# A change to a kernel

A Trainium2 kernel in raw Bass. Each change is traced through the code before it is run; then its result is given, and at the end why.

## The inputs

From the reference program:

~~~python
D_MODEL = 1024
BATCH = 1
SEQ = 256
DEPTH = 2
MLA_HEADS = 8
MLA_NOPE = 64
MLA_ROPE = 32
MLA_V = 64
MLA_QK = MLA_NOPE + MLA_ROPE
MLA_Q_RANK = 256
MLA_KV_RANK = 128
ROPE_THETA = 10000.0
Q_BLOCK = 128
MOBA_HEADS = 8
MOBA_HEAD_DIM = 64
MOBA_W = MOBA_HEADS * MOBA_HEAD_DIM
MOBA_BLOCK = 256
MOBA_TOPK = 3
MOBA_Q_CHUNK = 16
S5_GROUP = 16
S5_GROUPS = D_MODEL // S5_GROUP
S5_STATE = 64
S5_CHUNK = 128
DT_MIN = 1e-3
DT_MAX = 1e-1
D_FF = 4 * D_MODEL
EPS = 1e-6
N_EVEN = (DEPTH + 1) // 2
N_ODD = DEPTH // 2
IN_SIZES = [MLA_Q_RANK, MLA_KV_RANK, MLA_ROPE, MOBA_W, MOBA_W, MOBA_W]
IN_COLS = sum(IN_SIZES)
IN_SPLITS = [int(v) for v in np.cumsum(IN_SIZES)[:-1]]
MIX_WIDTH = MLA_HEADS * MLA_V + MOBA_W
DEPTH_2 = 1
D_MIX = D_MODEL
CONV_CH = D_MIX // 2
CONV_GROUPS = 8
CONV_K = 3
N_HEADS = 8
N_KV_HEADS = 2
HEAD_DIM = 64
ATTN_WIDTH = N_HEADS * HEAD_DIM
KV_WIDTH = N_KV_HEADS * HEAD_DIM
IN_WIDTH = 3 * CONV_CH + ATTN_WIDTH + 2 * KV_WIDTH
WINDOW = 128
BLOCK = 128
def setup_inputs(seed=0):
    out = dict(first_inputs(seed))
    for name, value in second_inputs(seed + 1).items():
        if name != "x":
            out[name + "_2"] = value
    return out
def setup_inputs(seed=0):
    import zlib
    import numpy as np
    out = dict(_drawn_inputs(seed))
    spreads = {}
    factors = {'mix_norm_g': 5.642,
     'g_cq': 8.0,
     'g_ckv': 8.0,
     'g_qn_mla': 8.0,
     'g_kn_mla': 8.0,
     'g_qn_moba': 8.0,
     'g_kn_moba': 8.0,
     'lam_re': 64.0,
     'lam_im': 30.368,
     'log_dt': 34.544,
     'b_re': 40.392,
     'b_im': 41.152,
     'c_re': 42.0,
     'c_im': 40.736,
     'b_ada_2': 3.953,
     'norm1_g_2': 2.674,
     'q_norm_g_2': 8.0,
     'k_norm_g_2': 8.0,
     'sinks_2': 200.0,
     'rel_bias_2': 11.591,
     'conv_out_g_2': 102.439,
     'attn_out_g_2': 100.492,
     'norm2_g_2': 30.16,
     'ffn_norm_g': 4.872,
     'peer_wq_2': 3.788,
     'peer_keys_2': 3.868,
     'peer_u_2': 4.853,
     'peer_v_2': 3.876}
    for name, (base, spread) in spreads.items():
        noise = np.random.default_rng([zlib.crc32(name.encode()), seed]).standard_normal(out[name].shape)
        drawn = base * np.exp(spread * noise) if base else spread * noise
        out[name] = jnp.asarray(drawn.astype(out[name].dtype))
    for name, factor in factors.items():
        out[name] = (out[name] * factor).astype(out[name].dtype)
    return out
~~~

## The kernel

This version passes the check below. Parts that the changes do not touch are left out, as marked.

~~~python
import math
from contextlib import ExitStack
import concourse.bass as bass
from concourse import mybir
import numpy as np
ALU = mybir.AluOpType
ACT = mybir.ActivationFunctionType
AX = mybir.AxisListType
F32 = mybir.dt.float32
F32R = mybir.dt.float32r
U32 = mybir.dt.uint32
I32 = mybir.dt.int32
NEG = -1.0e30
EPS = 1e-6
UNIT = 1024
NRAW = 4
CUT = 512
NHL = 4
AHEAD = 3
NGA = 84
OFF_X = 0
OFF_RING = 32768
OFF_XR = OFF_RING + NRAW * UNIT
OFF_GB = OFF_XR + 2048
OFF_HN = OFF_GB + 2048
OFF_SM = OFF_HN + 2048
def small_layout():
    cols = [("ident", 128), ("cmask", 128), ("iota", 128), ("bones", 128), ("ones", 128),
            ("cos", 32), ("sin", 32), ("hpar", 2), ("iota16", 16),
            ("mixg", 16), ("ffng", 16), ("n1g", 8), ("n2g", 8), ("gcq", 2), ("gckv", 1),
            ("gqmla", 1), ("gkmla", 1), ("gqmoba", 1), ("gkmoba", 1), ("qng", 1), ("kng", 1),
            ("c", 8), ("bada", 32), ("convw", 12), ("convg", 4), ("attng", 4), ("dskip", 8),
# ... lines 33 to 38 left out
SML, SMN = small_layout()
OFF_ST = OFF_SM + SMN
NST = 420
OFF_SCR = OFF_ST + NST
WORDS = OFF_SCR + 512
class Line:
    def __init__(self, eng, sem):
        self.eng, self.sem, self.n, self.todo, self.seen = eng, sem, 0, [], {}
        self.prev = None
    def wait(self, *after):
        for tok in after:
            if tok is None:
                continue
            if isinstance(tok, list):
                self.wait(*tok)
                continue
            sem, val = tok
            if self.seen.get(id(sem), 0) < val:
                self.seen[id(sem)] = val
                self.todo.append(lambda s=sem, v=val: self.eng.wait_ge(s, v))
    def __call__(self, fn, *after, inc=True):
        self.wait(*after)
        if inc:
            self.n += 1
            self.todo.append(lambda: fn(self.eng).then_inc(self.sem, 1))
            self.prev = (self.sem, self.n)
            return self.prev
        self.todo.append(lambda: fn(self.eng))
        return None
    def dma(self, fn, sem, *after):
        self.wait(*after)
        self.todo.append(lambda: fn(self.eng).then_inc(sem, 16))
    def run(self):
        for t in self.todo:
            t()
def build(nc, T, out):
    ctx = ExitStack()
    with ctx:
        ar = ctx.enter_context(nc.sbuf_tensor("arena", [128, WORDS], F32))
        hth = ctx.enter_context(nc.sbuf_tensor("act_hi", [128, 2048], F32R))
        htl = ctx.enter_context(nc.sbuf_tensor("act_lo", [128, 2048], F32R))
        wh = ctx.enter_context(nc.sbuf_tensor("w_hi", [128, NHL * CUT], F32R))
        wl = ctx.enter_context(nc.sbuf_tensor("w_lo", [128, NHL * CUT], F32R))
        ps = [ctx.enter_context(nc.psum_tensor(f"ps{i}", [128, 512], F32)) for i in range(8)]
        sem = lambda n: ctx.enter_context(nc.semaphore(n))
        P = Line(nc.tensor, sem("pe_done"))
        D = Line(nc.vector, sem("dve_done"))
        A = Line(nc.scalar, sem("act_done"))
        G = Line(nc.gpsimd, sem("pool_done"))
        ring_sem = [sem(f"ring{i}") for i in range(NRAW)]
        in_sem = sem("inputs")
# ... lines 90 to 95 stand in the diff
            for d in dims:
                n *= d
            ap = ar[p0:p1, off:off + n]
            if len(dims) == 2:
                ap = ap.rearrange("p (a b) -> p a b", a=dims[0])
            elif len(dims) == 3:
                ap = ap.rearrange("p (a b c) -> p a b c", a=dims[0], b=dims[1])
            return ap
        def sm(name, p1=128):
            o, n = SML[name]
            return ar[0:p1, OFF_SM + o:OFF_SM + o + n]
        def B(ap, shape):
            return ap.to_broadcast(list(shape))
        def bank(i, *dims, off=0):
            n = 1
            for d in dims:
                n *= d
            ap = ps[i][:, off:off + n]
            if len(dims) == 2:
                ap = ap.rearrange("p (a b) -> p a b", a=dims[0])
            elif len(dims) == 3:
                ap = ap.rearrange("p (a b c) -> p a b c", a=dims[0], b=dims[1])
            return ap
        fr = [[] for _ in range(8)]
        st_at = [0]
        def stat(n):
            assert st_at[0] + n <= NST - 32
            o = OFF_ST + st_at[0]
            st_at[0] += n
            return o
        plan = []
        for j, n in enumerate((512, 512, 512, 416)):
            plan += [("w_in", T[f"w_in{j}"][u], 2 * n, 2) for u in range(4)]
        plan += [("w_o", T["w_o"][u], UNIT, 2) for u in range(8)]
        for layer in range(2):
            ff = [("w_ff1", T["w_ff1"][layer, u], UNIT, 2) for u in range(32)]
            ff += [("w_ff2", T["w_ff2"][layer, u], UNIT, 2) for u in range(32)]
            plan += ff
            if layer == 0:
                plan += [("w_glu", T["w_glu"][u], UNIT, 2) for u in range(16)]
        plan += [("w_qkv", T["w_qkv0"][u], UNIT, 2) for u in range(4)]
        plan += [("w_qkv", T["w_qkv1"][u], 512, 2) for u in range(4)]
        plan += [("w_conv", T["w_conv"][u], UNIT, 2) for u in range(12)]
        plan += [("w_out", T["w_out"][u], UNIT, 2) for u in range(8)]
        plan += [("peer_wq", T["peer_wq"][u], UNIT, 2) for u in range(16)]
        plan += [("keys", T["keys"][u], UNIT, 0) for u in range(2)]
        plan += [("peer_u", T["peer_u"][u], UNIT, 2) for u in range(128)]
        plan += [("peer_v", T["peer_v"][u], UNIT, 2) for u in range(128)]
        raw_free = {}
        cuts = [(i, c) for i, x in enumerate(plan) for c in range(x[3])]
        hl_ready, hl_free = {}, {}
        at = dict(plan=0, made=0, taken=0)
        def raw(i):
            o = OFF_RING + (i % NRAW) * UNIT
            return ar[:, o:o + plan[i][2]], (ring_sem[i % NRAW], 16 * (i // NRAW + 1))
        def cut_weights(n):
# ... lines 152 to 156 left out
            free = hl_free.get(n - NHL)
            hi, lo = wh[:, o:o + w], wl[:, o:o + w]
            A(act(hi, src, ACT.Copy), landed, free)
            D(tt(lo, src, hi.bitcast(F32), ALU.subtract), A.prev, free)
            raw_free[i] = [D.prev]
            hl_ready[n] = [A.prev, D.prev]
        def take(name):
# ... lines 164 to 169 left out
            while at["made"] <= min(n + AHEAD, len(cuts) - 1):
# ... lines 171 to 181 left out
        def mms(lst, after=()):
            tok = None
            for k, (o, l, r, s, e) in enumerate(lst):
                tok = P(lambda eng, o=o, l=l, r=r, s=s, e=e: eng.matmul(o, l, r, start=s, stop=e),
                        *(after if k == 0 else ()), inc=(k == len(lst) - 1))
            return tok
        def p3(o, l, r, s, e):
            return [(o, l[0], r[0], s, False), (o, l[0], r[1], False, False), (o, l[1], r[0], False, e)]
        def tps(lst, after=()):
            tok = None
            for k, (o, i, idn) in enumerate(lst):
                tok = P(lambda eng, o=o, i=i, idn=idn: eng.transpose(o, i, idn),
                        *(after if k == 0 else ()), inc=(k == len(lst) - 1))
            return tok
        ident = sm("ident")
        xr = V(OFF_XR, 2, 1024)
        HH = hth[:, :].rearrange("p (a b) -> p a b", a=8)
        HL = htl[:, :].rearrange("p (a b) -> p a b", a=8)
# ... lines 200 to 205 left out
        def tt(o, a, b, op):
            return lambda e: e.tensor_tensor(o, a, b, op)
        def ts(o, a, s1, s2, op0, op1=None):
            if op1 is None:
# ... lines 210 to 213 left out
        def act(o, a, f, **k):
            return lambda e: e.activation(o, a, f, **k)
        def cp(o, a):
            return lambda e: e.tensor_copy(o, a)
        def rstd(ss, n, dst, *after):
            D(ts(dst, ss, 1.0 / n, EPS, ALU.mult, ALU.add), *after)
# ... lines 220 to 255 stand in the diff
                    D(tt(dst, dst, B(h.unsqueeze(2), [128, 4, 128]), ALU.add), D.prev)
                if cut:
                    A(act(HH[sl], dst, ACT.Copy), D.prev, free)
                    his.append(A.prev)
                    toks.append(A.prev)
                    if n > 0:
                        low(n - 1)
                else:
# ... lines 264 to 269 stand in the diff
            for _ in gen:
                pass
            return P.prev
        def weave(main, side):
            for _ in main:
                next(side, None)
        def lin_tok_steps(name, n, lhs, ready, done, b0=0):
            bks = (b0, b0 + 1)
            ready_of = ready if callable(ready) else lambda k: ready
            for k in range(8):
                h, l, ok, no = take(name)
                lst = []
                for t in range(2):
                    lst += p3(bank(bks[t], n), [x[:, k, t * 128:(t + 1) * 128] for x in lhs], (h, l), k == 0, k == 7)
                tk = mms(lst, [ok, ready_of(k)] + ([fr[bks[0]], fr[bks[1]]] if k == 0 else []))
                hl_free[no] = tk
                if k < 7:
                    yield
            for t in range(2):
                done(t, bks[t], tk)
            yield
        def lin_T(name, bk, half, ready, free=()):
            for _ in lin_T_steps(name, bk, half, ready, free):
                pass
            return P.prev
        def lin_T_steps(name, bk, half, ready, free=()):
            for c in range(2):
                h, l, ok, no = take(name)
                h, l = [x.rearrange("p (k n) -> p k n", k=4) for x in (h, l)]
                lst = []
                for kk in range(4):
# ... lines 301 to 319 stand in the diff
        pj_tok = {}
        def block(j, b0):
            n = (512, 512, 512, 416)[j]
            def done(t, bk, tk):
# ... lines 324 to 330 stand in the diff
            so = stat(4)
            s4 = ar[:, so:so + 4]
            for t in range(2):
                A(act(V(SC + 768, 256), proj[:, t, 0:256], ACT.Square, accum_out=s4[:, t:t + 1]), pj_tok[0], A.prev)
# ... lines 335 to 338 left out
            A(act(s4, s4, ACT.Sqrt), D.prev)
# ... lines 340 to 348 left out
            gc = ar[:, OFF_SM + SML["gcq"][0]:OFF_SM + SML["gcq"][0] + 3]
# ... lines 350 to 354 left out
            for t in range(2):
                D(tt(cT[:, :, t * 128:(t + 1) * 128], bank(4 + t, 4, 128)[:, 0:3, :], B(gc.unsqueeze(2), [128, 3, 128]),
# ... lines 357 to 359 left out
        for _ in block(0, 0):
            pass
        side = c_norms()
        weave(block(1, 2), side)
        for _ in side:
            pass
        qm = V(QM, 2, 768)
        kv = V(KV, 2, 1024)
        for k in range(2):
            src = V(RANK + 768 * k, 768)
            tk = mms([(bank(2 + 2 * t + hf, 384), cT[:, k, t * 128:(t + 1) * 128], src[:, 384 * hf:384 * hf + 384],
# ... lines 371 to 379 left out
        for hf in range(2):
            tk = mms([(bank(6 * t + hf, 512), cT[:, 2, t * 128:(t + 1) * 128], src[:, 512 * hf:512 * hf + 512],
# ... lines 382 to 386 left out
        cosv = sm("cos").rearrange("p (t a d) -> p t a d", t=2, a=1)
        sinv = sm("sin").rearrange("p (t a d) -> p t a d", t=2, a=1)
        rtmp = [V(SC + 2048 + 256 * m, 2, 8, 16) for m in range(4)]
        def rope(src, dst, nh, *after):
            c, s = B(cosv, [128, 2, nh, 16]), B(sinv, [128, 2, nh, 16])
            x1, x2 = src[:, :, :, 0:16], src[:, :, :, 16:32]
            m = [r[:, :, 0:nh, :] for r in rtmp]
            D(tt(m[0], x1, c, ALU.mult), *after)
            D(tt(m[1], x2, s, ALU.mult))
            D(tt(m[2], x1, s, ALU.mult))
            D(tt(m[3], x2, c, ALU.mult))
            D(tt(dst[:, :, :, 0:16], m[0], m[1], ALU.subtract), D.prev)
            return D(tt(dst[:, :, :, 16:32], m[2], m[3], ALU.add), D.prev)
# ... lines 400 to 402 left out
        def scale_heads(src, n, d, got, key, *after):
            so = stat(n)
            r = ar[:, so:so + n]
# ... lines 406 to 412 left out
            A(act(r, r, ACT.Sqrt), D.prev)
# ... lines 414 to 416 left out
            got[key] = D(tt(src, src, B(r.unsqueeze(2), [128, n, d]), ALU.mult), D.prev)
        sq_free = [None]
        def heads_T(src, nh, d, t, dst, gain, ready, got, key):
            held = None
            for b in range((nh + 3) // 4):
# ... lines 422 to 424 left out
                tk = tps([(ps[bk][0:d, k * 128:(k + 1) * 128], src[:, (4 * b + k) * d:(4 * b + k + 1) * d], ident)
                          for k in range(m)], [ready, fr[bk]])
# ... lines 427 to 437 left out
        def mla_prep():
            rope(kr4, kr4, 1, pj_tok[0], c_r[0])
            r = D.prev
            for t in range(2):
                A(act(kf4[:, t, :, 64:96], B(kr4[:, t, :, :], [128, 8, 32]), ACT.Copy), r)
# ... lines 443 to 451 left out
            for t in range(2):
                yield from heads_T(V(KF + 768 * t, 768), 8, 96, t, kt1, sm("gkmla", 96), prep["k1"], prep, "kt1")
            for t in range(2):
                yield from heads_T(V(QM + 768 * t, 768), 8, 96, t, qt1, sm("gqmla", 96), prep["q1"], prep, "qt1")
        def moba_prep():
            for which, dst, g in ((1, kt2, "gkmoba"), (0, qt2, "gqmoba")):
                for t in range(2):
# ... lines 459 to 461 left out
                    yield from heads_T(src, 8, 64, t, dst, sm(g, 64), prep[which, t], prep, "t2")
        def attention(units, ready):
            n = len(units)
            base = ATT_ST
            tok = [dict() for _ in units]
# ... lines 467 to 471 left out
            def scores(u):
                c = units[u]
                bk = u % 2
                tok[u]["s"] = mms([(bank(bk, 2, c["K"])[:, h, :], c["q"][h], c["k"][h], True, True) for h in range(2)],
                                  [ready(u), fr[bk]])
            def mask(u):
# ... lines 478 to 482 left out
                if c["bias"] is not None:
                    D(tt(sv, sp, c["bias"], ALU.add), tok[u]["s"], war)
                elif K == 128:
                    D(tt(sv, sp, B(sm("cmask").unsqueeze(1), [128, 2, 128]), ALU.add), tok[u]["s"], war)
                else:
                    D(tt(sv[:, :, 128:256], sp[:, :, 128:256], B(sm("cmask").unsqueeze(1), [128, 2, 128]), ALU.add),
# ... lines 489 to 493 left out
                if c["sink"] is not None:
# ... lines 495 to 498 left out
            def exps(u):
# ... lines 500 to 503 left out
                if units[u]["sink"] is not None:
                    A(act(SE[:, u, :], SE[:, u, :], ACT.Exp), tok[u]["m"])
                tok[u]["e"] = A.prev
            def norm(u):
                sv, dn = sbuf(u), DN[:, u, :]
                if units[u]["sink"] is not None:
# ... lines 510 to 528 left out
            def values(u):
# ... lines 530 to 533 left out
                tok[u]["o"] = mms([(ps[bk][64 * h:64 * h + 64, 0:128], c["v"][h][kb], pt[:, h * nk + kb, :],
                                    kb == 0, kb == nk - 1) for h in range(2) for kb in range(nk)],
                                  [tok[u]["pt"], fr[bk]])
            def out_copy(u):
# ... lines 538 to 543 stand in the diff
                    if 0 <= step - k < n:
                        stages[k](step - k)
# ... lines 546 to 551 stand in the diff
        for fam in range(2):
            qt, kt, d = ((qt1, kt1, 96), (qt2, kt2, 64))[fam]
            for hp in range(4):
                for t in range(2):
# ... lines 556 to 564 left out
        def att_ready(u):
            if u < 8:
                return [prep["kt1"], prep["qt1"], kv_r, got_in]
            return [prep["t2"], pj_tok[3], got_in]
        def mixer0():
            moba = moba_prep()
            steps = attention(units, att_ready)
            for step in range(8):
                next(steps)
                for _ in range(3):
                    next(moba, None)
                yield
            for _ in moba:
                pass
            yield from steps
        side = mla_prep()
        weave(block(2, 6), side)
        weave(block(3, 6), side)
        for _ in side:
            pass
        heads_banks[0] = (6, 7)
        for _ in mixer0():
# ... lines 587 to 593 stand in the diff
                    if gate is None:
                        D(tt(xs, bank(bk, 512), xs, ALU.add), tk)
                    else:
                        tmp = V(OFF_HN + 512 * t, 512)
# ... lines 598 to 604 stand in the diff
            oT_r += cut_act(HH[:, 2 * c:2 * c + 2, :], HL[:, 2 * c:2 * c + 2, :], oT[:, 2 * c:2 * c + 2, :], att, P.prev)
        x_r = mix_out("w_o", oT_r)
        EO, BO, WO, CI = 16384, 8192, 10240, 13312
        CO = stat(16)
        cond = ar[:, CO:CO + 8]
        ct2 = ar[:, CO + 8:CO + 16]
        MT = OFF_ST + NST - 32
        modT = V(MT, 4, 8)
        gb = V(OFF_GB, 2, 1024)
        def ada_setup():
            A(act(ct2, sm("c"), ACT.Exp, scale=-1.0), got_in)
            D(ts(ct2, ct2, 1.0, None, ALU.add), A.prev)
            D(lambda e: e.reciprocal(ct2, ct2), D.prev)
            D(tt(cond, ct2, sm("c"), ALU.mult), D.prev)
# ... lines 619 to 624 left out
        def ada_fetch(n, *after):
            if n < ada_at["stop"]:
                A.dma(lambda e, n=n: e.dma_start(ada_slot(n), T["w_ada"][n]), ada_sem[n % 4], ada_used.get(n - 4),
# ... lines 628 to 652 left out
        def ada_use():
            if ada_at["pending"] is None:
                return
            n, acc, tok = ada_at["pending"]
            ada_at["pending"] = None
            part, j = n // 4, n % 4
# ... lines 659 to 665 stand in the diff
                          for m in range(2)], [tok, fr[7]])
                b0 = OFF_SM + SML["bada"][0] + 8 * row + 2 * j
                D(tt(modT[:, row, 2 * j:2 * j + 2], ps[7][:, 0:2], ar[:, b0:b0 + 2], ALU.add), tk)
            fr[7] = [D.prev]
# ... lines 670 to 677 left out
        def down(name, units, src_of, ready_of, ada=False):
            nxt = None
            for q in range(4):
                hq_free[q] = P.prev
            nxt = cut_pair(src_of(0), 0, ready_of(0))
            for j in range(units // 2):
                (hi, lo), ok2 = nxt
                for m in range(2):
                    for hf in range(2):
                        h, l, ok, no = take(name)
                        lst = []
                        for t in range(2):
                            lst += p3(bank(2 + 2 * t + hf, 512), [x[:, m, t * 128:(t + 1) * 128] for x in (hi, lo)],
                                      (h, l), j == 0 and m == 0, j == units // 2 - 1 and m == 1)
                        tk = mms(lst, [ok, ok2] + (fr[2] + fr[3] + fr[4] + fr[5] if j == 0 and m == 0 else []))
                        hl_free[no] = tk
# ... lines 694 to 700 left out
        def ffn(layer, x_ready, war, ada=False, side=None):
            hr = norm_T(sm("ffng")[:, 8 * layer:8 * layer + 8], x_ready, 0)
            if ada:
                hn_free[0] = P.prev
                ada_part(ada, hn_free[0])
            aT = V(0, 32, 256)
            done = {}
            for j in range(16):
                bk = j % 2
                for m in range(2):
                    tk = lin_T("w_ff1", bk, m, hr, fr[bk] if m == 0 else ())
# ... lines 712 to 714 left out
                    if side is not None:
                        next(side, None)
                d = aT[:, 2 * j:2 * j + 2, :]
                A(act(d, bank(bk, 2, 256), ACT.Relu), tk, war, hr)
                fr[bk] = [A.prev]
                done[j] = D(tt(d, d, d, ALU.mult), A.prev)
            tk = down("w_ff2", 32, lambda j: V(512 * j, 512), lambda j: done[j], ada)
            while ada and (ada_at["n"] < ada or ada_at["pending"]):
                ada_load()
                ada_use()
            toks = []
            for t in range(2):
                for hf in range(2):
                    b = 2 + 2 * t + hf
                    xs = xr[:, t, 512 * hf:512 * (hf + 1)]
                    D(tt(xs, bank(b, 512), xs, ALU.add), tk)
                    fr[b] = [D.prev]
                toks.append(D.prev)
            return toks, tk
# ... lines 734 to 736 left out
        def s5_prep(war):
            L, LI, LT = sm("lre"), sm("lim"), sm("ldt")
# ... lines 739 to 741 left out
            A.dma(lambda e: e.dma_start(V(4096, 1024), T["b5"]), key_sem, war)
            A.dma(lambda e: e.dma_start(V(5120, 1024), T["c5"]), key_sem)
# ... lines 744 to 805 left out
            G(lambda e: e.memset(Er[:, :, 0:1], 1.0), war)
            G(lambda e: e.memset(Ei[:, :, 0:1], 0.0))
            G(cp(pr, cs), base)
            G(cp(pi, sn))
            qr, qi, q1 = row(23), row(24), row(25)
            n = 1
            while n < 256:
                for o in range(0, n, 32):
                    w = min(32, n)
                    tm = V(OFF_HN, 32, w)
                    a, b = B(pr.unsqueeze(2), [128, 32, w]), B(pi.unsqueeze(2), [128, 32, w])
                    lo, up = slice(o, o + w), slice(n + o, n + o + w)
                    G(tt(tm, Ei[:, :, lo], b, ALU.mult), G.prev)
                    G(tt(Er[:, :, up], Er[:, :, lo], a, ALU.mult))
                    G(tt(Er[:, :, up], Er[:, :, up], tm, ALU.subtract), G.prev)
                    G(tt(tm, Er[:, :, lo], b, ALU.mult), G.prev)
                    G(tt(Ei[:, :, up], Ei[:, :, lo], a, ALU.mult))
                    G(tt(Ei[:, :, up], Ei[:, :, up], tm, ALU.add), G.prev)
                G(tt(qr, pr, pr, ALU.mult))
                G(tt(q1, pi, pi, ALU.mult))
                G(tt(qi, pr, pi, ALU.mult))
                G(tt(pr, qr, q1, ALU.subtract), G.prev)
                G(tt(pi, qi, qi, ALU.add), G.prev)
                n *= 2
            S5["e"] = G.prev
# ... lines 831 to 833 left out
            hp = sm("hpar")
            for ri, dst in ((0, BTr), (1, BTi)):
                for h in range(2):
                    D(ts(dst[:, :, 64 * h:64 * h + 64], bl[:, ri, :, :], hp[:, h:h + 1], None, ALU.mult), bc_r)
# ... lines 838 to 840 left out
            crb, cib = B(cr.unsqueeze(2), [128, 32, 16]), B(ci.unsqueeze(2), [128, 32, 16])
# ... lines 842 to 849 left out
            for h in range(2):
                mask = sm("bones")[:, 64 * h:64 * h + 1]
# ... lines 852 to 856 left out
            S5["r"] = ex
        S5 = {}
        BTr, BTi = V(BO, 8, 128), V(BO + 1024, 8, 128)
        W1, W1n, W2 = V(WO, 32, 32), V(WO + 1024, 32, 32), V(WO + 2048, 32, 32)
        side = s5_prep([att, x_r[1]])
        x_r, ff_last = ffn(0, x_r, att, ada=64, side=side)
        assert next(side, None) is None and "tab" in S5
        tab_r, e_ready, r_ap = S5["tab"], S5["e"], S5["r"]
        hr = norm_T(sm("mixg")[:, 8:16], x_r, 6144, extra=e_ready, cut=False)
        hT = V(6144, 8, 256)
        def ring5(base, n, m):
            return lambda q: [V(b + 256 * k, 256) for b in [base[q % m]] for k in range(n)]
        turned = ring5([0, 1024], 4, 2)
        vbuf = ring5([2048, 2560], 2, 2)
# ... lines 871 to 875 left out
        tq = [dict() for _ in range(32)]
        def s5_in(q):
# ... lines 878 to 880 left out
            bu[q] = mms([(bank(bk, 2, 256)[:, 0, :], BTr[rows, c, :], hT[rows, c, :], True, True),
                         (bank(bk, 2, 256)[:, 1, :], BTi[rows, c, :], hT[rows, c, :], True, True)],
                        [hr, tab_r, fr[bk]])
        def s5_turn(q):
# ... lines 885 to 896 left out
            G(tt(v1, a1, a2, ALU.add), dm, tq[q - 2]["h"] if q > 1 else None)
            G(tt(v2, a3, a4, ALU.subtract))
            tq[q]["v"] = G.prev
        def s5_scan(q):
            v1, v2 = vbuf(q)
            h1, h2 = hbuf(q)
            rb = B(r_ap[:, q:q + 1], [128, 256])
# ... lines 904 to 907 left out
        def s5_back(q):
# ... lines 909 to 913 left out
            G(tt(a2, h2, ei, ALU.mult), tq[q]["h"], pe_c.get(q - 3))
            G(tt(a3, h1, ei, ALU.mult))
            tq[q]["a"] = [D.prev, G.prev]
        def s5_out(q):
# ... lines 918 to 921 left out
            pe_c[q] = mms([(yo, W1[:, q, :], a1, True, False), (yo, W1n[:, q, :], a2, False, False),
                           (yo, W2[:, q, :], a3, False, False), (yo, W2[:, q, :], a4, False, True)],
                          [tq[q]["a"], fr[yb] if j == 0 else None])
        def s5_gelu(q):
# ... lines 926 to 929 left out
            ds = sm("dskip")[:, c:c + 1]
# ... lines 931 to 934 left out
            tk = cut_act(HH[:, c, :], HL[:, c, :], g, A.prev, ff_last)
# ... lines 936 to 946 left out
        for j in range(2):
# ... lines 948 to 950 left out
            def gates(t, bk, tk, j=j):
# ... lines 952 to 955 left out
                fr[vb] = [D.prev]
                fr[bk] = [A.prev]
                xs = xr[:, t, 512 * j:512 * (j + 1)]
                D(tt(xs, xs, s, ALU.add), D.prev)
                glu_free[t] = D.prev
            lin_tok("w_glu", 512, (HH, HL), g_tok, vals, 0 if j == 0 else 4)
            tk = lin_tok("w_glu", 512, (HH, HL), g_tok, gates, 2)
        x_r, ff_last = ffn(1, [D.prev, D.prev], [tk, D.prev], ada=96)
        gs = stat(8)
        gsc = ar[:, gs:gs + 8]
        D(stt(gsc, modT[:, 1, :], 1.0, sm("n1g"), ALU.add, ALU.mult), D.prev)
        hr = norm_T(gsc, x_r, 20480, shift=modT[:, 0, :], extra=D.prev)
        WB = 16384
        A.dma(lambda e: e.dma_start(V(WB, 2048), T["wbias"]), key_sem, ff_last, x_r)
        A.dma(lambda e: e.dma_start(V(WB + 2048, 256), T["wmask"]), key_sem)
        wb_in = (key_sem, 64)
        wb = V(WB, 8, 256)
        wb_r = D(tt(wb, wb, B(V(WB + 2048, 256).unsqueeze(1), [128, 8, 256]), ALU.add), wb_in)
        pj2 = V(4096, 2, 768)
        pj2_t = []
        for j, n in enumerate((512, 256)):
# ... lines 977 to 983 stand in the diff
        cvT = V(CV, 12, 256)
        cv = lambda k: cvT[:, k, :]
        yT = V(YC, 4, 256)
        y_r = {}
        def conv_chunk(c, ready):
            cg, hh, bg = cv(3 * c), cv(3 * c + 1), cv(3 * c + 2)
            y = yT[:, c, :]
            G(tt(cg, cg, hh, ALU.mult), ready)
            D(ts(y, cg, cw[:, 2, c:c + 1], None, ALU.mult), G.prev)
            D(stt(y[:, 1:256], cg[:, 0:255], cw[:, 1, c:c + 1], y[:, 1:256], ALU.mult, ALU.add), D.prev)
            D(stt(y[:, 2:256], cg[:, 0:254], cw[:, 0, c:c + 1], y[:, 2:256], ALU.mult, ALU.add), D.prev)
            y_r[c] = G(tt(y, y, bg, ALU.mult), D.prev)
        def conv_steps():
            for j in range(6):
                bk = 6 + j % 2
                for m in range(2):
                    for _ in lin_T_steps("w_conv", bk, m, hr, fr[bk] if m == 0 else ()):
                        yield
                A(act(cvT[:, 2 * j:2 * j + 2, :], bank(bk, 2, 256), ACT.Copy), P.prev, ff_last, x_r)
                fr[bk] = [A.prev]
                ready = A.prev
                yield
                if j in (1, 2, 4, 5):
                    conv_chunk({1: 0, 2: 1, 4: 2, 5: 3}[j], ready)
# ... lines 1008 to 1011 left out
        oT2 = V(OO2, 4, 256)
        units = []
        for hp in range(4):
            for t in range(2):
# ... lines 1016 to 1018 left out
                so = OFF_SM + SML["sinks"][0] + 2 * hp
                units.append(dict(K=K, q=[qt3[0:64, h, t * 128:(t + 1) * 128] for h in hs],
                                  k=[kt3[0:64, kh, 0:K]] * 2,
                                  v=[[pj2[:, kb, 640 + 64 * kh:704 + 64 * kh] for kb in range(2)]] * 2,
                                  bias=wb[:, 2 * hp:2 * hp + 2, 128 * (1 - t):256], sink=ar[:, so:so + 2],
                                  o=oT2[:, hp, t * 128:(t + 1) * 128]))
        def window():
            sq_free[0] = [ff_last, x_r]
            for t in range(2):
                q = pj2[:, t, 0:512]
                yield from scale_heads(q.rearrange("p (a b) -> p a b", a=8), 8, 64, prep, ("q", t), pj2_t[0])
                yield
                k = pj2[:, t, 512:640]
                yield from scale_heads(k.rearrange("p (a b) -> p a b", a=2), 2, 64, prep, ("k", t), pj2_t[1])
                yield
# ... lines 1034 to 1050 stand in the diff
            D(ts(s2, bank(bk, 2, 256), 1.0, EPS, ALU.mult, ALU.add), tk)
            fr[bk] = [D.prev]
            A(act(s2, s2, ACT.Sqrt), D.prev)
            rooted = A.prev
            yield
            D(lambda e: e.reciprocal(s2, s2), rooted)
            r = D.prev
            for m in range(2):
                D(stt(src[:, m, :], src[:, m, :], gain[:, m:m + 1], s2[:, m, :], ALU.mult, ALU.mult), r)
            A(act(HH[:, c:c + 2, :], src, ACT.Copy), D.prev, hT_free)
            hi = A.prev
# ... lines 1062 to 1073 stand in the diff
        hr = norm_T(gsc, x_r, 20480, shift=modT[:, 2, :], extra=D.prev)
        X = V(0, 128, 256)
        QP, SCO = 28672, 24576
        qp = V(QP, 16, 256)
        scs = V(SCO, 2, 16, 128)
        att_all = [D.prev, A.prev, P.prev]
        for j in range(8):
            bk = j % 2
            for m in range(2):
                tk = lin_T("peer_wq", bk, m, hr, fr[bk] if m == 0 else ())
# ... lines 1084 to 1086 left out
        kw = [take_raw("keys") for _ in range(2)]
        sc_t = {}
        for b in range(4):
            src, landed, i = kw[b // 2]
            k8 = src.rearrange("p (a b) -> p a b", a=8)
            for t in range(2):
                bk = 2 + (4 * t + b) % 4
                tk = mms([(bank(bk, 4, 128)[:, m, :], qp[:, 4 * b + m, t * 128:(t + 1) * 128], k8[:, 4 * (b % 2) + m, :],
# ... lines 1095 to 1102 left out
        def u_pair(j):
            for m in range(2):
                yield from lin_T_steps("peer_u", j % 2, m, hr, fr[j % 2] if m == 0 else ())
            u_done[j] = P.prev
        u_done = {}
        def u_out(j, spread_to=0, ready=None):
            bk, tk = j % 2, u_done[j]
            xs = X[:, 2 * j:2 * j + 2, :]
            toks = []
            if spread_to < 256:
                A(act(xs[:, :, spread_to:256], bank(bk, 2, 256)[:, :, spread_to:256], ACT.Gelu_apprx_tanh), tk, ready,
                  att_all)
                toks.append(A.prev)
            if spread_to > 0:
# ... lines 1117 to 1119 left out
                D(tt(xs[:, :, 0:spread_to], xs[:, :, 0:spread_to], w, ALU.mult), A.prev, ready)
                u_scr[0] = D.prev
                toks.append(D.prev)
            fr[bk] = [A.prev]
            u_tok[j] = toks
# ... lines 1125 to 1137 left out
        def top16(jobs, *after):
            tok = [list(after), list(after)]
# ... lines 1140 to 1151 left out
        def select():
            for t in range(2):
# ... lines 1154 to 1159 left out
                for q in (slice(0, 4), slice(4, 8)):
                    D(tt(CAND[:, q], B(va[:, q, 0, :].unsqueeze(3), [128, 4, 16, 16]),
                         B(va[:, q, 1, :].unsqueeze(2), [128, 4, 16, 16]), ALU.add), D.prev)
# ... lines 1163 to 1197 left out
                itv = V(OFF_GB, 3, 256)[:, :, t * 128:(t + 1) * 128]
# ... lines 1199 to 1202 left out
        side = select()
        for j in range(NGA // 2):
            for n, _ in enumerate(u_pair(j)):
                if n % 2:
                    next(side, None)
            u_out(j)
        for _ in side:
            pass
        it_r = picked["all"]
        iaT, ibT, gT_ = V(OFF_GB, 256), V(OFF_GB + 256, 256), V(OFF_GB + 512, 256)
        nib, ng = V(OFF_GB + 768, 64, 2), V(OFF_GB + 896, 64, 2)
# ... lines 1214 to 1216 left out
        iota = sm("iota")
# ... lines 1218 to 1228 left out
        def spread_ones(s):
# ... lines 1230 to 1232 left out
            ia4 = B(iaT[:, 4 * s:4 * s + 4].unsqueeze(2), [128, 4, 128])
            D(tt(oa, ia4, B(iota.unsqueeze(1), [128, 4, 128]), ALU.is_equal), *before)
            made = [D.prev]
            for k in range(4):
# ... lines 1237 to 1240 left out
                elif k == 1 or k == 2 and s % 2:
                    made.append(G(ts(ob[:, k, :], iota, ibT[:, n:n + 1], g1, ALU.is_equal, ALU.mult), *before))
# ... lines 1243 to 1246 left out
        def spread_mm(s, oa, ob, made):
            bk = 2 + s % 4
            tk = mms([(bank(bk, 4, 128)[:, k, :], oa[:, k, :], ob[:, k, :], True, True) for k in range(4)],
# ... lines 1250 to 1254 left out
        s, evaced, known, late, gen, ones = 0, 0, NGA // 2, None, None, None
        for i, (j, n) in enumerate(cuts_left):
# ... lines 1257 to 1259 left out
            next(gen)
            if n == 3:
                next(gen, None)
            if late is not None:
# ... lines 1264 to 1268 left out
            if due:
                if ones is not None:
                    spread_mm(*ones)
                ones = (s, *spread_ones(s))
# ... lines 1273 to 1277 left out
        spread_mm(*ones)
        while spread_q:
# ... lines 1280 to 1283 left out
        tk = down("peer_v", 128, lambda j: V(512 * j, 512), lambda j: [spread, u_tok[j]])
        outd = out.rearrange("a (t p) d -> p (a t) d", p=128)
        for t in range(2):
            for hf in range(2):
                b = 2 + 2 * t + hf
                xs = xr[:, t, 512 * hf:512 * (hf + 1)]
                tmp = V(OFF_HN + 512 * (2 * t + hf), 512)
                D(tt(tmp, bank(b, 512), gb[:, 1, 512 * hf:512 * (hf + 1)], ALU.mult), tk, spread)
                D(tt(xs, tmp, xs, ALU.add), D.prev)
            A.dma(lambda e, t=t: e.dma_start(outd[:, t, :], xr[:, t, :]), out_sem, D.prev)
# ... lines 1294 to 1299 stand in the diff
        @block.sync
        def _(e):
            loads.run()
        @block.scalar
        def _(e):
            A.run()
        @block.gpsimd
        def _(e):
            G.run()
        @block.vector
        def _(e):
            D.run()
        @block.tensor
        def _(e):
            P.run()
def _cols(v, n):
    return np.ascontiguousarray(v.reshape(n, 128).T)
# ... lines 1317 to 1330 left out
def _arrays(a):
# ... lines 1332 to 1338 left out
    sml["ones"] = np.ones((128, 128), f)
# ... lines 1340 to 1346 left out
    sml["mixg"] = np.concatenate([_cols(a["mix_norm_g"][l], 8) for l in range(2)], 1)
# ... lines 1348 to 1360 left out
    sml["attng"] = _cols(a["attn_out_g_2"][0], 4)
    sml["dskip"] = _cols(a["d_skip"][0], 8)
    sml["sinks"] = np.broadcast_to(a["sinks_2"][0], (128, 8))
    st = lambda v: v.reshape(32, 128).T
# ... lines 1365 to 1367 left out
    small = np.concatenate([np.broadcast_to(sml[n], (128, w)).astype(f) for n, (_, w) in SML.items()], 1)
    r = {"small": small, "x": a["x"][0]}
    r["gb"] = np.broadcast_to(np.concatenate([ba[2], ba[5]]), (128, 2048))
    w = a["w_in"][0]
    for j in range(3):
        r[f"w_in{j}"] = _units_tok(w[:, 512 * j:512 * j + 512])
# ... lines 1374 to 1391 left out
    r["w_out"] = _units_tok(a["w_out_2"][0])
# ... lines 1393 to 1401 left out
def kernel(**inputs):
# ... lines 1403 to 1407 left out
    T = {}
    feed = {}
    for name, v in arrays.items():
        feed[f"in_{name}"] = v
        T[name] = nc.dram_tensor(f"in_{name}", v.shape, _mybir.dt.from_np(v.dtype), kind="ExternalInput").ap()
# ... lines 1413 to 1416 left out
~~~

## The check

Each version is built for the chip and then run in the instruction-level simulator with its race detector on. The run must end, and the outputs must be finite and agree with the reference within bounds. A version can fail by a data race, a semaphore race, a deadlock, NaN or inf, wrong values, a read of memory that it has not written, or a refusal by the build. The simulator fills memory that was never written with NaN and refuses most reads of bytes that still belong to an earlier tile.

## Change 1, to the kernel above

~~~diff
--- before.py
+++ after.py
@@ -90,6 +90,8 @@
         out_sem = sem("outputs")
         key_sem = sem("bias_in")
         rank_sem = sem("rank_weights")
+        gb_sem = sem("gate_bias")
+        x_sem = [sem(f"x{t}") for t in range(2)]
         ada_sem = [sem(f"ada{i}") for i in range(4)]
         def V(off, *dims, p0=0, p1=128):
             n = 1
@@ -220,36 +222,43 @@
             A(act(dst, dst, ACT.Sqrt), D.prev)
             return D(lambda e: e.reciprocal(dst, dst), A.prev)
         norm_tp = {}
-        def norm_T(gain, ready, at_raw, shift=None, extra=None, cut=True):
+        first_half = [None]
+        def by_k(h):
+            return lambda k: h[0] if k < 4 else h[1]
+        def norm_T(gain, ready, at_raw, shift=None, extra=None, cut=True, early_root=True):
             hT = V(at_raw, 8, 256)
             free = P.prev
             toks, his = [], []
-            so = stat(2)
+            so = stat(3)
             ss = ar[:, so:so + 2]
+            if early_root:
+                A(act(ar[:, so + 2:so + 3], sm("ones")[:, 0:1], ACT.Sqrt), got_in)
             for t in range(2):
                 A(act(hn[:, t, :], xr[:, t, :], ACT.Square, accum_out=ss[:, t:t + 1]), ready[t], extra)
             sq = A.prev
             rstd(ss, 1024, ss, sq)
             rs = D.prev
             def low(n):
-                t, b = n // 2, n % 2
+                t, b = n % 2, n // 2
                 sl = (slice(None), slice(4 * b, 4 * b + 4), slice(t * 128, (t + 1) * 128))
                 toks.append(D(tt(HL[sl], hT[sl], HH[sl].bitcast(F32), ALU.subtract), his[n], free))
+                if n == 1:
+                    first_half[0] = list(toks)
             for n in range(4):
-                t, b = n // 2, n % 2
+                t, b = n % 2, n // 2
                 half = slice(512 * b, 512 * b + 512)
                 hd = D(ts(hn[:, t, half], xr[:, t, half], ss[:, t:t + 1], None, ALU.mult), rs)
                 bk = 4 + n
                 tp = tps([(bank(bk, 4, 128)[:, k, :], hn[:, t, (4 * b + k) * 128:(4 * b + k + 1) * 128], ident)
-                          for k in range(4)], [hd, fr[bk]])
+                          for k in range(4)], [hd, fr[bk], got_in])
                 norm_tp[n] = tp
             for n in range(4):
-                t, b = n // 2, n % 2
+                t, b = n % 2, n // 2
                 bk = 4 + n
                 sl = (slice(None), slice(4 * b, 4 * b + 4), slice(t * 128, (t + 1) * 128))
                 dst = hT[sl]
                 g = gain[:, 4 * b:4 * b + 4]
-                D(tt(dst, bank(bk, 4, 128), B(g.unsqueeze(2), [128, 4, 128]), ALU.mult), norm_tp[n], free)
+                D(tt(dst, bank(bk, 4, 128), B(g.unsqueeze(2), [128, 4, 128]), ALU.mult), norm_tp[n], free, got_in)
                 fr[bk] = [D.prev]
                 if shift is not None:
                     h = shift[:, 4 * b:4 * b + 4]
@@ -264,6 +273,7 @@
                     toks.append(D.prev)
             if cut:
                 low(3)
+                return [first_half[0], toks]
             return toks
         def lin_tok(name, n, lhs, ready, done, b0=0):
             gen = lin_tok_steps(name, n, lhs, ready, done, b0)
@@ -301,19 +311,22 @@
                     k = 4 * c + kk
                     lst += p3(bank(bk, 2, 256)[:, half, :], (h[:, kk, :], l[:, kk, :]), (HH[:, k, :], HL[:, k, :]),
                               k == 0, k == 7)
-                hl_free[no] = mms(lst, [ok, ready] + list(free))
+                hl_free[no] = mms(lst, [ok, ready[c]] + list(free))
                 yield
+        for t in range(2):
+            A.dma(lambda e, t=t: e.dma_start(xr[:, t, :], T["x"][128 * t:128 * t + 128, :]), x_sem[t])
         A.dma(lambda e: e.dma_start(V(OFF_SM, SMN), T["small"]), in_sem)
-        A.dma(lambda e: e.dma_start(xr, T["x"].rearrange("(t p) d -> p t d", p=128)), in_sem)
-        A.dma(lambda e: e.dma_start(V(OFF_GB, 2048), T["gb"]), in_sem)
-        got_in = (in_sem, 48)
+        got_x = [(x_sem[0], 16), (x_sem[1], 16)]
+        got_in = (in_sem, 16)
         RANK = 28800
         G.dma(lambda e: e.dma_start(V(RANK, 2, 768), T["w_uq"].rearrange("k p n -> p k n")), rank_sem, got_in)
         G.dma(lambda e: e.dma_start(V(RANK + 1536, 1024), T["w_ukv"]), rank_sem)
         got_rank = (rank_sem, 32)
+        G.dma(lambda e: e.dma_start(V(OFF_GB, 2048), T["gb"]), gb_sem)
+        got_gb = (gb_sem, 16)
+        hT_r = norm_T(sm("mixg")[:, 0:8], got_x, 22528, early_root=False)
         for n, d in (("gqmla", 96), ("gqmoba", 64), ("qng", 64)):
             qg_r = D(ts(sm(n), sm(n), float(d) ** -0.5, None, ALU.mult), got_in)
-        hT_r = norm_T(sm("mixg")[:, 0:8], [got_in, got_in], 22528)
         PROJ, QM, KV, KF, OO = 0, 3904, 5440, 7488, 9024
         QT1, KT1, QT2, KT2, SC = 11072, 13120, 15168, 17216, 19264
         proj = V(PROJ, 2, 1952)
@@ -324,7 +337,7 @@
                 A(act(proj[:, t, 512 * j:512 * j + n], bank(bk, n), ACT.Copy), tk)
                 fr[bk] = [A.prev]
                 pj_tok[j] = A.prev
-            return lin_tok_steps("w_in", n, (HH, HL), hT_r, done, b0)
+            return lin_tok_steps("w_in", n, (HH, HL), by_k(hT_r), done, b0)
         cT = V(SC, 3, 256)
         c_r = []
         def c_norms():
@@ -538,6 +551,7 @@
                 bk = 4 + u % 2
                 A(act(units[u]["o"], ps[bk][:, 0:128], ACT.Copy), tok[u]["o"])
                 fr[bk] = [A.prev]
+                att_out[u] = A.prev
             stages = [scores, mask, exps, norm, turn, copy, values, out_copy]
             for step in range(n + len(stages) - 1):
                 for k in range(len(stages) - 1, -1, -1):
@@ -546,6 +560,7 @@
                 att_r[0] = A.prev
                 yield
         att_r = [None]
+        att_out = {}
         ATT_ST = 24576
         oT = V(OO, 8, 256)
         units = []
@@ -587,7 +602,7 @@
             pass
         heads_banks[0] = (2, 3, 4, 5)
         att = att_r[0]
-        def mix_out(wname, ready, gate=None):
+        def mix_out(wname, ready, gate=None, side=iter(())):
             for j in range(2):
                 def done(t, bk, tk, j=j):
                     xs = xr[:, t, 512 * j:512 * (j + 1)]
@@ -598,7 +613,7 @@
                         D(tt(tmp, bank(bk, 512), gate[:, 512 * j:512 * (j + 1)], ALU.mult), tk)
                         D(tt(xs, tmp, xs, ALU.add), D.prev)
                     fr[bk] = [D.prev]
-                lin_tok(wname, 512, (HH, HL), ready, done, 2 * j)
+                weave(lin_tok_steps(wname, 512, (HH, HL), ready, done, 6 if gate is not None and j == 0 else 2 * j), side)
             return [D.prev, D.prev]
         oT_r = []
         for c in range(4):
@@ -659,7 +674,7 @@
             if part in (2, 5):
                 tk = mms([(bank(7, 256), sm("ones"), acc, True, True)], [tok, fr[7]])
                 g = gb[:, 0 if part == 2 else 1, 256 * j:256 * (j + 1)]
-                D(tt(g, bank(7, 256), g, ALU.add), tk, got_in)
+                D(tt(g, bank(7, 256), g, ALU.add), tk, got_gb)
             else:
                 row = {0: 0, 1: 1, 3: 2, 4: 3}[part]
                 tk = mms([(ps[7][:, m:m + 1], acc[:, 128 * m:128 * (m + 1)], sm("ones")[:, 0:1], True, True)
@@ -977,7 +992,7 @@
             def done(t, bk, tk, j=j, n=n):
                 A(act(pj2[:, t, 512 * j:512 * j + n], bank(bk, n), ACT.Copy), tk, ff_last, x_r)
                 fr[bk] = [A.prev]
-            lin_tok("w_qkv", n, (HH, HL), hr, done, 2 * j)
+            lin_tok("w_qkv", n, (HH, HL), by_k(hr), done, 2 * j)
             pj2_t.append(A.prev)
         CV, YC = 0, 14336
         cw = sm("convw").rearrange("p (j c) -> p j c", j=3)
@@ -1034,17 +1049,11 @@
                 yield from heads_T(q, 8, 64, t, qt3, sm("qng", 64), prep["q", t], prep, "q3")
                 yield from heads_T(k, 2, 64, t, kt3, sm("kng", 64), prep["k", t], prep, "k3")
             yield from attention(units, lambda u: [prep["q3"], prep["k3"], wb_r])
-        side = window()
-        weave(conv_steps(), side)
-        hT_free = P.prev
-        for _ in side:
-            pass
-        att = att_r[0]
         w_ready = {}
         def group_rms(c, src, gain, sq_at, *after):
             s2 = V(sq_at, 2, 256)
             A(act(s2, src, ACT.Square), *after)
-            bk = c // 2
+            bk = (6, 7, 0, 1)[c // 2]
             tk = mms([(bank(bk, 2, 256)[:, m, :], sm("bones"), s2[:, m, :], True, True) for m in range(2)],
                      [A.prev, fr[bk]])
             yield
@@ -1062,12 +1071,26 @@
             yield
             D(tt(HL[:, c:c + 2, :], src, HH[:, c:c + 2, :].bitcast(F32), ALU.subtract), hi, hT_free)
             w_ready[c] = w_ready[c + 1] = [hi, D.prev]
+        att_out.clear()
+        side = window()
+        weave(conv_steps(), side)
+        hT_free = P.prev
         gens = [group_rms(c, yT[:, c:c + 2, :], sm("convg")[:, c:c + 2], 3072 + 256 * c, y_r[c], y_r[c + 1])
                 for c in (0, 2)]
-        gens += [group_rms(4 + c, oT2[:, c:c + 2, :], sm("attng")[:, c:c + 2], 10240 + 256 * c, att) for c in (0, 2)]
-        while gens:
-            gens = [g for g in gens if next(g, 1) is None]
-        x_r = mix_out("w_out", lambda k: w_ready[k], gate=gb[:, 0, :])
+        for _ in side:
+            for g in gens:
+                next(g, None)
+        for g in gens:
+            for _ in g:
+                pass
+        gens = [group_rms(4 + c, oT2[:, c:c + 2, :], sm("attng")[:, c:c + 2], 10240 + 256 * c,
+                          *[att_out[u] for u in range(2 * c, 2 * c + 4)]) for c in (0, 2)]
+        def rest():
+            for _ in range(4):
+                for g in gens:
+                    next(g, None)
+                yield
+        x_r = mix_out("w_out", lambda k: w_ready[k], gate=gb[:, 0, :], side=rest())
         gs = stat(8)
         gsc = ar[:, gs:gs + 8]
         D(stt(gsc, modT[:, 3, :], 1.0, sm("n2g"), ALU.add, ALU.mult), D.prev)
@@ -1294,6 +1317,7 @@
         A.wait((out_sem, 32))
         assert at["plan"] == len(plan)
         loads = Line(nc.sync, None)
+        loads.wait(got_x)
         for i, (_, ap, words, _) in enumerate(plan):
             loads.dma(lambda e, ap=ap, i=i: e.dma_start(raw(i)[0], ap), ring_sem[i % NRAW], raw_free.get(i - NRAW))
         block = ctx.enter_context(nc.Block())
~~~

### Trace

1. Hunks in order.
- `gb_sem` and `x_sem[0..1]` are added.
- `norm_T` takes `stat(3)`, adds an optional dummy Sqrt into `so + 2`, visits tiles as `t, b = n % 2, n // 2`, adds `got_in` waits, and returns `[first_half, toks]` when `cut`.
- `lin_T_steps` waits `ready[c]`.
- x arrives by two DMAs, one semaphore each. `in_sem` now counts only `small` (16). `gb` moves to the gpsimd queue. The `qg_r` scaling moves after the first `norm_T`.
- `w_in` and `w_qkv` use `by_k`.
- `att_out[u]` is recorded in `out_copy`.
- `mix_out` weaves a `side` and uses banks 6, 7 for gated j=0.
- The gate bias add waits `got_gb`.
- `group_rms` moves up, with banks (6, 7, 0, 1). Conv norms interleave with attention; attention norms interleave with `w_out`.
- `loads` waits `got_x`.

2. Input semaphores. Each `x_sem[t]` gets one +16 and is waited at 16, and `in_sem` gets one +16 and is waited at 16. `rank_sem` gets two DMAs and is waited at 32, the full sum. `gb_sem` gets 16 and is waited at 16. No intermediate count of two DMAs in flight is used, which is the hazard the Trainium skill's DMA page describes. The slices `T["x"][128*t:128*t+128, :]` fill `xr[:, t, :]` as [128, 1024], the same layout as the old rearrange.

3. Who touches x, small and gb before arrival? The A Square waits `ready[t]` = `x_sem[t]`. The D multiply reads `xr` after `rs`, which follows the A Sqrt in `rstd`, which follows both squares. Transposes read `ident` and now wait `got_in`; the gain multiply also waits it. With `early_root=False`, A needs no `small` data in this norm. The first printed access to gb is `D(tt(g, bank(7, 256), g, ALU.add), tk, got_gb)`; later readers are on D, which has passed that wait.

4. The moved `qg_r`. The gains are scaled in place on D after the norm's D instructions. The printed gain users are in `heads_T`, behind `c_norms` and `rope`, which wait on later `D.prev` values. Those counts include the scaling. The `heads_T` lines themselves are left out, but the token's name and value remain available.

5. Does the half token cover the right columns? n=0: (t0,b0), n=1: (t1,b0), n=2: (t0,b1), n=3: (t1,b1). `low(0)` is emitted at n=1 and `low(1)` at n=2. At that snapshot `toks` is [hi0, hi1, lo0, hi2, lo1]. So HH and HL for k=0..3, both t, are covered. `low(3)` then completes `toks`. In `lin_T_steps`, c=0 uses k 0..3 and c=1 uses k 4..7; `by_k` splits at 4 likewise. The match is exact.

6. Type of `ready` at each caller. `w_ff1`, `w_conv`, `peer_wq` and `peer_u` pass `hr` from cutting norms, so `ready[c]` is a list. The S5 norm has `cut=False` and returns flat `toks`, used only inside a wait list by `s5_in`. In `ffn`, `A(act(d, ...), tk, war, hr)` gets nested lists, and `wait` recurses on lists. That matters because hT is at 0 and aT overlaps it: the wait includes `toks` in full, so the last `low` read at hT[k=4..7] precedes the overwrite. X in the peer part is guarded by `att_all`, taken after the norm.

7. Stat space. Six norms add six columns against `NST - 32` = 388. Among the requests: norms 18, c_norms 4, moba 32, window 20, CO 16, two gs 16. MLA head scales, attention and selection are partly left out, so the total cannot be formed. The growth is small. The odd offset that `stat(3)` causes is still a 4-byte fp32 boundary, legal for SBUF operands. The dummy Sqrt writes a private column and reads `ones` after `got_in`.

8. `att_out`. It is cleared before `window()` runs and filled at each `out_copy`. Layer-1 units are appended hp outer, t inner, so u = 2*hp + t. Group c=0 reads oT2[0:2], units 0..3; c=2 reads units 4..7. `range(2*c, 2*c+4)` gives precisely those. The starred lists are built after `side` is exhausted, so no key is missing.

9. Conv norms beside attention. Scratch is 3072..3584 for c=0 and 3584..4096 for c=2; cvT ends at 3072 and pj2 begins at 4096. yT is at 14336, wb at 16384, and attention scratch starts at 24576. QT3/KT3/OO2 addresses are in lines left out; nothing printed overlaps. HH/HL[0:4] writes wait `hT_free`, set after the last w_conv matmul; scores and values read qt3, kt3, pj2 and pt instead. Both generators are advanced only after `hT_free` has its value.

10. Banks there. Conv norms take banks 6, 7, whose last conv evacuations are in `fr`. Attention's printed banks are 0, 1 (scores) and 4, 5 (values); the turn bank is hidden, but any user going through `fr` is ordered. The statistic is read by D and `fr[bk] = [D.prev]` follows. No cross-yield `A.prev` is used: `tk`, `rooted`, `r` and `hi` are saved before another generator can advance the counters.

11. Does `w_ready[4]` exist when asked? `group_rms` has three yields: after the matmul, after the root, after `hi`. The fourth `next` does the HL write and sets `w_ready`. In `weave`, k=0,1,2,3 each yield and are followed by one `next(side)`, four in all. The k=4 trip then calls `w_ready[4]`, just set for both groups. k=0..3 use `w_ready[0..3]`, completed by the drain loop.

12. Deadlock in that interleave? `take` at k=4 emits cut n+3, which reuses the slot freed by the k=3 matmul; that waits for conv tokens and its weight cut, behind what PE has queued ahead of it. The norm's A and D work is queued behind cuts freed by earlier matmuls, and its P work behind matmuls k=0. PE's k=4 wait refers to A and D instructions already queued. No cycle appears.

13. Banks and scratch in `rest()`. The norms use 0 and 1, main j=0 uses 6 and 7, and j=1 uses 2 and 3, all with `fr` waits. s2 at 10240..11264 is written by A after A has queued unit 7's `out_copy`, which waited for unit 7's values matmul. Thus even if keys or queries lie there, their PE reads have finished. HH[4:8] writes wait `hT_free`; w_out k=0..3 reads HH[0:4] only.

14. The removed `att = att_r[0]`. Printed later guards use `att_all` = D, A, P counts taken after the norm, which is stronger. Lines 1084 to 1086 are left out, so they carry no finding. The gated `tmp` and the following Square on hn stay ordered by `D.prev` as returned.

15. Weighing: no printed line gives a fault. Residual doubt lies in the unseen stat total and the qt3/kt3 placement against 3072..4096. The riskiest new access is the w_out matmul at k=4 reading HH[4:8] mid-weave, closed by `w_ready[c] = w_ready[c + 1] = [hi, D.prev]` on the fourth `next`. The forecast is a pass.

Verdict before the run: it passes the check (chance of passing: 88 in 100).

### Result

The version passed the check.

## Why change 1 passed

A near version failed with a data race:

~~~text
RaceCondition: Single-core race (core 0)
READ(arena) without proper synchronization with prior op WRITE(arena) that updates inputs to 16, but this READ only waited on inputs >= 0. The prior op is SDMA packets on HWDGE queue of Activation (qActDynamicHW) engines 0,1,2,3,4,5,6,7,8,9,10,11,12,13,14,15 (#2 on engine 0).
Prior Instruction I-994 : ACT DMACopy out=[dt.float32@arena_set+43008:[[44891, 128], [1, 951]]] in=[dt.float32@in_small_set:[[951, 128], [1, 951]]] queue=qActDynamicHW mode=Copy oob_is_err=True cce_op=AluOpType.bypass single_packet=False ant_dge_precooked=True  update:S[inputs]+=16
[cut]
~~~

From that version to this one (the hunks that bear on the fault; 5 others are left out):

~~~diff
--- before.py
+++ after.py
@@ -251,5 +251,5 @@
                 bk = 4 + n
                 tp = tps([(bank(bk, 4, 128)[:, k, :], hn[:, t, (4 * b + k) * 128:(4 * b + k + 1) * 128], ident)
-                          for k in range(4)], [hd, fr[bk]])
+                          for k in range(4)], [hd, fr[bk], got_in])
                 norm_tp[n] = tp
             for n in range(4):
@@ -259,5 +259,5 @@
                 dst = hT[sl]
                 g = gain[:, 4 * b:4 * b + 4]
-                D(tt(dst, bank(bk, 4, 128), B(g.unsqueeze(2), [128, 4, 128]), ALU.mult), norm_tp[n], free)
+                D(tt(dst, bank(bk, 4, 128), B(g.unsqueeze(2), [128, 4, 128]), ALU.mult), norm_tp[n], free, got_in)
                 fr[bk] = [D.prev]
                 if shift is not None:
~~~

The delicate place is the first `norm_T`. Its `ready` used to be `got_in` at 48, so everything behind the Square also came after `small`. Now `got_x` covers only x, the `qg_r` scalings on D that wait `got_in` come after the norm, and `early_root=False` drops the dummy Sqrt that would wait `got_in`. The chain Square, `rstd`, `hd`, transpose therefore proves nothing about `ident` or `mixg`, which sit in the region that `T["small"]` fills. Two additions restore the order: `[hd, fr[bk], got_in]` before the transposes and `norm_tp[n], free, got_in` before the gain multiply.

In the listed hunks the near version differs only by lacking these two waits; five other hunks also differ and are not shown. The message names the write from `in_small_set` into the arena, update `S[inputs]+=16`, and a read that waited only for `inputs >= 0`. The reader is cut off; it is likely the PE transpose reading `ident`, since the gain multiply comes after it through `norm_tp`. Whether the gain multiply alone would be reported was not run.

The deciding rule is in the message and the Trainium skill's DMA page: a DMA's semaphore shows landed data only at its full count. x's semaphores say nothing about `small`, even though the same engine issued all three DMAs. The code shows that 16 is the full count of `in_sem`, which now has a single DMA.

The trace in hindsight. The forecast was right. Step 3 decided it: it asks who touches `small` before arrival and closes on the two added `got_in` waits, the same lines that the near version lacks. The recounts hold: 388 stat columns, snapshot of five tokens, four `next(side)` calls before k=4, scratch 3072..4096 and 10240..11264. Steps 4, 7, 9 and 10 leaned in part on left-out lines: the gain users in `heads_T`, the stat total, the qt3/kt3 placement and the turn bank. The pass settles these doubts for the simulator run; it settles nothing about the chip.

To carry over. When one shared input semaphore is split per tensor, list every engine's first read of each tensor and find a wait on that tensor's own DMA, because a chain that starts from another input's arrival need not cover it.
